# A change to a kernel

A Trainium2 kernel in raw Bass. Each change is traced through the code before it is run; then its result is given, and at the end why.

## The inputs

From the reference program:

~~~python
D_MODEL = 1024
BATCH = 1
SEQ = 1024
DEPTH = 1
DEC_BATCH = 8
DEC_SEQ = 4
PAST_LEN = 4096
PAGE_SIZE = 128
POOL_WINDOWS = (2, 4, 8, 16)
N_POOL_GROUPS = len(POOL_WINDOWS)
POOL_WIDTH = D_MODEL // 2
POOL_GROUP = POOL_WIDTH // N_POOL_GROUPS
POOL_HIST = max(POOL_WINDOWS) - 1
ATTN_GROUPS = ((128, 1), (512, 4), (2048, 16))
N_ATTN_GROUPS = len(ATTN_GROUPS)
HEAD_DIM = 64
HEADS_PER_GROUP = D_MODEL // 256
GROUP_WIDTH = HEADS_PER_GROUP * HEAD_DIM
ROPE_THETA = 10000.0
QB = 128
D_FF = 11 * D_MODEL // 4
CONV_W = 3
RMS_EPS = 1e-6
GATE_OFF = POOL_WIDTH + 3 * N_ATTN_GROUPS * GROUP_WIDTH
IN_WIDTH = GATE_OFF + 2 * D_MODEL
kernel_name = 'hybrid_pool_dilated_attn_convffn_step'
_drawn_inputs = setup_inputs
def setup_inputs(seed: int = 0) -> dict:
    key = jax.random.key(seed)
    ks = iter(jax.random.split(key, 32))
    def nrm(shape, scale):
        return scale * jax.random.normal(next(ks), shape, jnp.float32)
    wb = [min(w, PAST_LEN) for w, _ in ATTN_GROUPS]
    kvs = (DEPTH, DEC_BATCH)
    hd = (HEADS_PER_GROUP, HEAD_DIM)
    return {
        'x_prompt': nrm((BATCH, SEQ, D_MODEL), 1.0),
        'x_sample': nrm((DEC_BATCH, DEC_SEQ, D_MODEL), 1.0),
        'state_pool': nrm((DEPTH, DEC_BATCH, POOL_HIST, POOL_WIDTH), 1.0),
        'cache_k_w128': nrm(kvs + (wb[0],) + hd, 1.0),
        'cache_v_w128': nrm(kvs + (wb[0],) + hd, 1.0),
        'cache_k_w512': nrm(kvs + (wb[1],) + hd, 1.0),
        'cache_v_w512': nrm(kvs + (wb[1],) + hd, 1.0),
        'cache_k_w2048': nrm(kvs + (wb[2],) + hd, 1.0),
        'cache_v_w2048': nrm(kvs + (wb[2],) + hd, 1.0),
        'state_ffn_conv': nrm((DEPTH, DEC_BATCH, CONV_W - 1, 2 * D_FF), 1.0),
        'norm_mix_pre': 1.0 + nrm((DEPTH, D_MODEL), 0.05),
        'norm_mix_post': 1.0 + nrm((DEPTH, D_MODEL), 0.05),
        'norm_ffn_pre': 1.0 + nrm((DEPTH, D_MODEL), 0.05),
        'norm_ffn_post': 1.0 + nrm((DEPTH, D_MODEL), 0.05),
        'w_in': nrm((DEPTH, D_MODEL, IN_WIDTH), D_MODEL ** -0.5),
        'b_gate': nrm((DEPTH, 2 * D_MODEL), 0.1),
        'pool_w': nrm((DEPTH, N_POOL_GROUPS, POOL_GROUP, POOL_GROUP), POOL_GROUP ** -0.5),
        'pool_scale': 1.0 + nrm((DEPTH, POOL_WIDTH), 0.1),
        'w_branch_pool': nrm((DEPTH, POOL_WIDTH, D_MODEL), POOL_WIDTH ** -0.5),
        'w_branch_attn': nrm((DEPTH, GROUP_WIDTH, D_MODEL), GROUP_WIDTH ** -0.5),
        'w_out': nrm((DEPTH, D_MODEL, D_MODEL), D_MODEL ** -0.5),
        'ffn_w_up': nrm((DEPTH, D_MODEL, 2 * D_FF), D_MODEL ** -0.5),
        'ffn_conv_w': nrm((DEPTH, CONV_W, 2 * D_FF), CONV_W ** -0.5),
        'ffn_conv_b': nrm((DEPTH, 2 * D_FF), 0.02),
        'ffn_w_down': nrm((DEPTH, D_FF, D_MODEL), D_FF ** -0.5),
    }
def setup_inputs(seed=0):
    import zlib
    import numpy as np
    out = dict(_drawn_inputs(seed))
    spreads = {}
    factors = {'ffn_conv_b': 3.542}
    for name, (base, spread) in spreads.items():
        noise = np.random.default_rng([zlib.crc32(name.encode()), seed]).standard_normal(out[name].shape)
        drawn = base * np.exp(spread * noise) if base else spread * noise
        out[name] = __import__('jax').numpy.asarray(drawn.astype(out[name].dtype))
    for name, factor in factors.items():
        out[name] = (out[name] * factor).astype(out[name].dtype)
    return out
~~~

## The kernel

This version passes the check below. Parts that the changes do not touch are left out, as marked.

~~~python
from contextlib import ExitStack
import numpy as np
import concourse.bass as bass
from concourse import mybir
F32 = mybir.dt.float32
F32R = mybir.dt.float32r
ALU = mybir.AluOpType
ACT = mybir.ActivationFunctionType
AX_X = mybir.AxisListType.X
P = 128
D = 1024
KC = D // P
TP = 1024
NB, NT = 8, 4
TS = NB * NT
T = TP + TS
PAST = 4096
NH, DH = 4, 64
GW = NH * DH
WINDOWS = ((128, 1), (512, 4), (2048, 16))
NG = len(WINDOWS)
QKV = 3 * GW
POOLS = (2, 4, 8, 16)
PW = 512
HIST = 15
GATE = PW + NG * QKV
F = 2816
FC = F // P
SCALE = DH ** -0.5
EPS = 1e-6
NTILE = 9
LAST = T - P
OWN = P - TS
NBLK = 3
BW = T // NBLK
HALF, BH, HK = T // 2, T // 4, KC // 2
ORDER = (0, 4, 1, 5, 2, 6, 3, 7, 8)
U0 = NG * 8
# ... lines 39 to 42 left out
STRIDE = (1, 4, 8)
# ... lines 44 to 52 left out
    both = np.concatenate([cos, -sin, sin], axis=1)
    rows = np.stack([first_token(g, u) + STRIDE[g] * np.arange(P) for g in range(NG) for u in range(NU)]
                    + [np.tile(np.arange(TP, T), P // TS)])
# ... lines 56 to 69 left out
def build(nc, io):
    ctx = ExitStack()
    with ctx:
# ... lines 73 to 75 left out
        def at(offset):
            place = [base + offset]
            def sb(name, shape, dt=F32):
                t = nc.alloc_sbuf_tensor_at(name, shape, dt, offset=place[0])
                place[0] += -(-4 * int(np.prod(shape[1:])) // 64) * 64
                assert place[0] <= nc.sbuf_usable_end, name
                return t
            sb.end = lambda: place[0] - base
            return sb
        sb = at(0)
# ... lines 86 to 88 left out
        eps = sb("eps", [P, 1])
# ... lines 90 to 95 left out
        pss = sb("pss", [P, 2, NTILE])
        prms = sb("prms", [P, 2, NTILE])
        prstd = sb("prstd", [P, 2, NTILE])
        PNAT = sb.end()
# ... lines 100 to 109 left out
        TW = sb.end()
# ... lines 111 to 113 left out
        HT = sb.end()
        hT_hi = sb("hT_hi", [P, KC, T], F32R)
        hT_lo = sb("hT_lo", [P, KC, T], F32R)
        V = sb.end()
        sb = at(TW)
# ... lines 119 to 122 left out
        sb = at(V)
        xnat = sb("xnat", [P, NTILE, D])
        X_END = sb.end()
        sb = at(V)
# ... lines 127 to 132 left out
        sb = at(X_END)
# ... lines 134 to 140 left out
        sb = at(W_END)
# ... lines 142 to 146 left out
        Y = X_END
        sb = at(Y)
        poolT_hi = sb("poolT_hi", [P, 4, T], F32R)
        poolT_lo = sb("poolT_lo", [P, 4, T], F32R)
        Z = sb.end()
        merged = sb("merged", [P, KC, T])
        SPT = sb.end()
# ... lines 154 to 160 left out
        sb, sb_ = at(PNAT), at(SPT)
        vnat = [sb(f"vnat{s}", [P, GW]) for s in range(3)] + [sb_("vnat3", [P, GW])]
        assert sb.end() <= SAT_END and sb_.end() <= SPT_END
        sb = at(Z)
# ... lines 165 to 174 left out
        sb = at(PM)
# ... lines 176 to 178 left out
        sb = at(Z)
# ... lines 180 to 182 left out
        sb = at(Y)
# ... lines 184 to 189 left out
        sb = at(V)
# ... lines 191 to 202 left out
        sb = at(V)
# ... lines 204 to 214 left out
        sb = at(V)
# ... lines 216 to 221 left out
        sb = at(HT)
# ... lines 223 to 229 left out
        sb = at(Z + 4 * KC * T)
# ... lines 231 to 237 left out
        sb = at(HT)
        t_hi = {n: sb(f"t{n}_hi", [P, HK, HALF], F32R) for n in (1, 2, 3, 4)}
        t_sum = {1: h2_f[:, 0:HK, HALF:T], 2: h2_g[:, 0:HK, HALF:T], 3: h1[:, 0:HK, :], 4: h1[:, HK:KC, :]}
        t_lo = {1: h2_hi[:, 0:HK, HALF:T], 2: h2_lo[:, 0:HK, HALF:T], 3: h1_lo[:, 0:HK, :], 4: h1_lo[:, HK:KC, :]}
        RIGHT = {1: (h2_hi[:, 0:HK, 0:HALF], h2_lo[:, 0:HK, 0:HALF]), 2: (h2_hi[:, HK:KC, 0:HALF], h2_lo[:, HK:KC, 0:HALF]),
                 3: (h2_hi[:, HK:KC, HALF:T], h2_lo[:, HK:KC, HALF:T]), 4: (t_hi[4], t_lo[4]), 5: (t_hi[1], t_lo[1]),
# ... lines 244 to 256 stand in the diff
        chist = sb("chist", [P, 2, P])
        ctail = [sb(f"ctail{i}", [P, 2 + 2 * NB]) for i in range(2)]
        cnat = sb("cnat", [2 + 2 * NB, 2, P])
        assert sb.end() <= V
        u3 = at(XB)("u3", [P, 2, BH])
        ws_sum = [at(XB + 4 * D + 4 * HK * P * i)(f"ws_sum{i}", [P, HK, P]) for i in range(4)]
        sb = at(XB + 3 * 4 * D)
# ... lines 264 to 266 left out
        u2 = at(PNAT)("u2", [P, 2, BH])
        sb = at(Z + 4 * KC * T)
        cacc.append(sb("cacc1", [P, CW_]))
        cgel = sb("cgel", [P, CW_])
# ... lines 271 to 292 stand in the diff
        os_ = nc.dram_tensor("os", (NG, TP, OW), F32, kind="Internal").ap()
        ats = nc.dram_tensor("ats", (TS * NH, DH), F32, kind="Internal").ap()
        acts = nc.dram_tensor("acts", (F, T), F32, kind="Internal").ap()
        x2s = nc.dram_tensor("x2s", (T, D), F32, kind="Internal").ap()
# ... lines 297 to 302 left out
        w_dn = io["ffn_w_down"][0].rearrange("(k p) n -> k p n", p=P)
        yp, ys = io["y_prompt"][0], io["y_sample"].rearrange("b t d -> (b t) d")
# ... lines 305 to 314 left out
        def tokens(x, g, u, k):
            t0, step = first_token(g, u), STRIDE[g]
# ... lines 317 to 334 left out
        def tile_of(n):
            return (TP, TS) if n == 8 else (n * P, P)
# ... lines 337 to 346 left out
        x_in = [sem(f"x_in{n}") for n in range(4)]
        gain_in = sem("gain_in")
# ... lines 349 to 370 left out
        a_scored = sem("a_scored")
# ... lines 372 to 430 left out
        o_ss = sem("o_ss")
        o_rms = sem("o_rms")
# ... lines 433 to 441 left out
        act_ready = sem("act_ready")
        act_out = [sem(f"act_out{s}") for s in range(2)]
        ctail_done = sem("ctail_done")
        ctail_t = sem("ctail_t")
        cnat_done = sem("cnat_done")
        cnat_out = sem("cnat_out")
        wd_in = [sem(f"wd_in{s}") for s in range(4)]
        wd_hi_done = sem("wd_hi_done")
        wd_lo_done = sem("wd_lo_done")
        wd_used = sem("wd_used")
        f_mm = sem("f_mm")
        f_step = sem("f_step")
        f_free = sem("f_free")
        y_ready = sem("y_ready")
        y_out = [sem(f"y_out{s}") for s in range(3)]
        state_out = sem("state_out")
# ... lines 458 to 463 stand in the diff
        WQ0 = (16 * 14, 16 * NB * NG)
        PAIR_GP, PAIR_GA, PAIR_UP = 2, 10, 14
# ... lines 466 to 470 left out
        def _(sp):
            def load_x(i):
                n = ORDER[i]
                dst, rows = (xb[i % 4][0:TS, :], xs) if n == 8 else (xb[i % 4][:, :], xp[n * P:n * P + P])
# ... lines 475 to 483 left out
            def load_qw(g, part, k):
                q, width = g * 16 + 8 * part + k, (GW, 2 * GW)[part]
                c0 = PW + g * QKV + (2 * GW, 0)[part]
# ... lines 487 to 641 left out
            for i, n in enumerate(ORDER):
                t0, rows = tile_of(n)
# ... lines 644 to 651 left out
            def shift(dst, src):
                sp.dma_start(dst, src).then_inc(cache_out, 16)
            with sp.Fori(0, NB) as b:
                for a, name in ((0, "k"), (1, "v")):
                    load_up(b * 2 + (a + 1))
                    load_history(b * 2 + (a + 1))
                    for g, (w, _) in enumerate(WINDOWS):
                        shift(outs[name, g, "s"][bass.ds(b, 1), 0:w - NT, :], caches[g][a][bass.ds(b, 1), NT:w, :])
            shift(io["pool_s"][0, :, 0:HIST - NT, :], io["state_pool"][0, :, NT:HIST, :])
# ... lines 661 to 707 stand in the diff
                sp.wait_ge(zr_out[s], zr_stored(2 * NTILE + 6 + s))
            sp.wait_ge(v_out, 16)
# ... lines 710 to 713 left out
            sp.wait_ge(cnat_out, 32 * FC)
        @block.gpsimd
        def _(pool):
            pool.memset(eps[:, :], EPS).then_inc(pool_set, 1)
# ... lines 718 to 822 left out
            def store(i, x, more=True):
                f = i * 2 + x
                pool.wait_ge(act_ready, f + 1)
                pool.dma_start(acts[bass.ds(f * P, P), :], cact[x][:, :]).then_inc(act_out[x], 16)
                if more:
                    sums(f + 2)
                pool.wait_ge(cnat_done, f + 1)
                pool.dma_start(cp[:, bass.ds(f, 1)].rearrange("r o a p -> r (o a) p"), cnat[0:2, :, :]).then_inc(cnat_out, 16)
                pool.dma_start(cs[:, bass.ds(f, 1)].rearrange("r o a p -> r (o a) p"), cnat[2:2 + 2 * NB, :, :])\
                    .then_inc(cnat_out, 16)
            sums(1)
            with pool.Fori(0, FC // 2 - 1) as i:
                for x in range(2):
# ... lines 836 to 841 stand in the diff
                pe.nop().then_inc(s, n)
            for s in ht_turned:
# ... lines 844 to 853 left out
            def sample_rows(bank, w_hi, w_lo, width, k):
                passes = (((2 * TS, smp[k // HK][:, k % HK, :], w_hi), (TS, smp[k // HK][:, k % HK, 0:TS], w_lo)))
# ... lines 856 to 1120 left out
            def turn_tails(f):
                pe.wait_ge(ctail_done, f * 2 + 2)
                pe.wait_ge(cnat_done, f)
                for a in range(2):
                    last = pe.transpose(PS[0:2 + 2 * NB, 7, a * P:(a + 1) * P], ctail[a][:, :], ident[:, :])
                last.then_inc(ctail_t, 1)
# ... lines 1127 to 1141 left out
            def up(f, r, first=False):
# ... lines 1143 to 1175 left out
                pe.wait_ge(c_out, f * 7 + (U0 + 2))
                product(5, q + 5, slot[5], 4).then_inc(p_done, 1)
                pe.wait_ge(c_out, f * 7 + (U0 + 4))
                product(3, q + 6, slot[6], 0).then_inc(p_done, 1)
            pe.wait_ge(ht_done[1], 7 + 2)
            up(0, 0, True)
            with pe.Fori(0, (FC - 2) // 4) as i:
                for r in range(1, 5):
# ... lines 1184 to 1227 stand in the diff
                act.nop().then_inc(s, n)
            credit(ss_done, 1)
            credit(sig_done, 1)
            def split_turned(u, n):
                t0, c0 = (TP, OWN) if n == 8 else (n * P, 0)
                bank = 2 + 2 * u + 2 * (n % 2)
                act.wait_ge(ht_turned[u], n + 1 + 2)
                act.activation(hT_hi[:, :, t0:t0 + P - c0],
                               PS[:, bank:bank + 2, :].rearrange("p b (c t) -> p (b c) t", t=P)[:, :, c0:P],
                               ACT.Copy).then_inc(ht_hi[u], 1)
# ... lines 1238 to 1245 left out
            def square(n):
                act.wait_ge(xr_in[n % 4], 16 * (n // 4 + 1 + (n == 8)))
                act.wait_ge(ss_done, n + 1)
                act.activation(junk[:, :], xr[n % 4][:, :], ACT.Square, accum_out=ss[:, 0, n:n + 1]).then_inc(ss_done, 1)
                act.wait_ge(ss_done, n + 2)
                act.activation(rms[:, 0, n:n + 1], ss[:, 0, n:n + 1], ACT.Sqrt, bias=eps[:, 0:1], scale=1.0 / D)\
                   .then_inc(rms_done[0], 1)
            def split_qw(g, part, k):
                width, dst = ((GW, wv_hi), (2 * GW, wqk_hi))[part]
# ... lines 1255 to 1458 left out
            def out_turned(i):
# ... lines 1460 to 1463 left out
                both = PS[:, bank:bank + 2, :].rearrange("p b (c t) -> p (b c) t", t=P)
# ... lines 1465 to 1501 left out
            act.wait_ge(p_done, U0 + 1)
            act.activation(p1[:, :, :], PS[:, 2:4, 0:BH], ACT.Copy).then_inc(u_out, 1)
# ... lines 1504 to 1506 left out
            act.wait_ge(ht_done[1], 9 + 2)
            split_t(2, 1)
# ... lines 1509 to 1522 stand in the diff
                if a:
                    act.wait_ge(act_ready, f)
                act.activation(cacc[a][:, 2:CW_], cext[a][:, 2:CW_], ACT.Identity, scale=taps[2][:, bass.ds(f + a * FC, 1)],
                               bias=cb[:, bass.ds(f + a * FC, 1)]).then_inc(conv0[a], 1)
            def tails(f):
                act.wait_ge(ctail_t, f)
                for a in range(2):
                    act.activation(ctail[a][:, 0:2], cext[a][:, TP:TP + 2], ACT.Copy)
                    act.activation(ctail[a][:, 2:2 + 2 * NB].rearrange("p (b t) -> p b t", t=2),
                                   cext[a][:, 2 + TP:CW_].rearrange("p (b t) -> p b t", t=6)[:, :, 4:6], ACT.Copy).then_inc(ctail_done, 1)
# ... lines 1533 to 1540 left out
            def up(f, r, first=False, last=False):
# ... lines 1542 to 1556 left out
                if not last:
                    act.wait_ge(wq_in[0][0], f * 16 + (WQ0[0] + 32))
                    split_weights(f * 7 + 7, (7 * r + 7) % 4, tw_stage[0][:, 0:HK, :])
                    act.wait_ge(wq_in[0][1], f * 16 + (WQ0[0] + 32))
                    split_weights(f * 7 + 8, (7 * r + 8) % 4, tw_stage[0][:, HK:KC, :])
# ... lines 1562 to 1569 stand in the diff
                for r in range(1, 5):
# ... lines 1571 to 1601 stand in the diff
                dve.nop().then_inc(s, n)
            credit(ht_done[0], 2)
# ... lines 1604 to 1613 left out
            def scale(u, n, tiles, gain):
# ... lines 1615 to 1617 left out
            def low(u, n):
                t0, c0 = (TP, OWN) if n == 8 else (n * P, 0)
# ... lines 1620 to 1998 left out
            dve.wait_ge(t_sums, TS0 + 6)
# ... lines 2000 to 2003 left out
            dve.wait_ge(pool_set, 2)
            for a in range(2):
# ... lines 2006 to 2024 stand in the diff
                dve.tensor_tensor(cext[0][:, 2:2 + HALF].rearrange("p (b t) -> p b t", b=2), PS[:, 0:2, 0:BH], p1[:, :, :],
                                  ALU.add).then_inc(c_out, 1)
            def with_p6(f):
                dve.wait_ge(p_done, f * 7 + (U0 + 3))
                dve.tensor_tensor(u2[:, :, :], PS[:, 4:6, 0:BH], p1[:, :, :], ALU.add).then_inc(c_out, 1)
            def with_p7(f):
                dve.wait_ge(p_done, f * 7 + (U0 + 4))
                dve.wait_ge(c_out, f * 7 + (U0 + 2))
                dve.tensor_tensor(u3[:, :, :], PS[:, 2:4, 0:BH], u2[:, :, :], ALU.add).then_inc(c_out, 1)
# ... lines 2034 to 2075 left out
            def up(f, r, first=False, last=False, pair=None):
# ... lines 2077 to 2097 left out
                if not last:
                    low_weights(f * 7 + 7, (7 * r + 7) % 4, tw_stage[0][:, 0:HK, :])
                c21(f)
# ... lines 2101 to 2107 stand in the diff
            up(0, 0, first=True)
            dve.wait_ge(x2_out, 16 * NTILE + U0)
            with dve.Fori(0, (FC - 2) // 4) as i:
# ... lines 2111 to 2153 stand in the diff
        _OUT += [(f"{_n}{_w}_p", (1, 1, min(_w, TP), NH, DH)), (f"{_n}{_w}_s", (1, NB, _w, NH, DH))]
_OUT += [("conv_p", (1, 1, 2, 2 * F)), ("conv_s", (1, NB, 2, 2 * F))]
def kernel(**inputs):
# ... lines 2157 to 2160 left out
    io = {name: nc.dram_tensor(f"in_{name}", a.shape, mybir.dt.from_np(a.dtype), kind="ExternalInput").ap()
          for name, a in arrays.items()}
    io.update({name: nc.dram_tensor(f"out_{name}", shape, F32, kind="ExternalOutput").ap() for name, shape in _OUT})
# ... lines 2164 to 2166 left out
~~~

## The check

Each version is built for the chip and then run in the instruction-level simulator with its race detector on. The run must end, and the outputs must be finite and agree with the reference within bounds. A version can fail by a data race, a semaphore race, a deadlock, NaN or inf, wrong values, a read of memory that it has not written, or a refusal by the build. The simulator fills memory that was never written with NaN and refuses most reads of bytes that still belong to an earlier tile. The race detector takes semaphore waits and drains, with what follows from them, as order. Queue order serves between TensorE's matmuls and transposes, except in the row-tile case below; on another engine it does not order a compute instruction's write after an earlier compute instruction's read, whatever the distance. It also counts as data races, when nothing orders them, two engines on one PSUM bank and 32-partition quadrant, reads included; two matmuls from different row tiles of one tiling mode into one bank and quadrant; and two Pool instructions in which different Q7 cores both read or both write the same 16 partitions, the cores being counted from each operand's start partition. A wait on an engine's compute instruction covers its earlier compute instructions. Most reads of SBUF or PSUM bytes last written under another tensor's name are refused, padding included.

## Change 1, to the kernel above

~~~diff
--- before.py
+++ after.py
@@ -244,13 +244,10 @@
                  6: (t_hi[2], t_lo[2]), 7: (t_hi[3], t_lo[3])}
         CW_ = 2 + TP + NB * 6
         HT2 = sb.end()
-        wd_hi = [sb("wd_hi0", [P, D], F32R), at(HT + 4 * HK * HALF)("wd_hi1", [P, D], F32R)]
-        wd_lo = [sb("wd_lo0", [P, D], F32R), at(HT + 4 * HK * HALF + 4 * D)("wd_lo1", [P, D], F32R)]
-        sb_ = at(HT + 2 * 4 * HK * HALF)
-        as_stage = [sb("as_stage0", [P, 3 * P]), sb_("as_stage1", [P, 3 * P])]
-        as_hi = [sb("as_hi0", [P, 3 * P], F32R), sb_("as_hi1", [P, 3 * P], F32R)]
-        as_lo = [sb("as_lo0", [P, 3 * P], F32R), sb_("as_lo1", [P, 3 * P], F32R)]
-        wd_stage = [at(TW + 4 * D * i)(f"wd_stage{i}", [P, D]) for i in range(2)]
+        dw_hi, dw_lo = [sb("dw_hi0", [P, 512], F32R)], [sb("dw_lo0", [P, 512], F32R)]
+        da_hi, da_lo = [sb("da_hi0", [P, 512], F32R)], [sb("da_lo0", [P, 512], F32R)]
+        ds = [sb("ds0", [P, 2, 512])]
+        C2 = at(HT2 + 3 * 4096)("C2", [P, 4, D])
         cext = [sb(f"cext{i}", [P, CW_]) for i in range(2)]
         cacc = [sb("cacc0", [P, CW_])]
         cact = [sb("cact0", [P, T])]
@@ -271,22 +268,73 @@
         RING = TW + 2 * 4 * KC * P
         wr_hi = [at(RING + 4 * KC * P * i)(f"wr_hi{i}", [P, HK, P], F32R) for i in range(4)]
         wr_lo = [at(RING + 4 * KC * P * i + 4 * HK * P)(f"wr_lo{i}", [P, HK, P], F32R) for i in range(4)]
-        for i, sb in ((2, at(Y)), (3, at(Z))):
-            wd_stage.append(sb(f"wd_stage{i}", [P, D]))
-            wd_hi.append(sb(f"wd_hi{i}", [P, D], F32R))
-            wd_lo.append(sb(f"wd_lo{i}", [P, D], F32R))
-            as_stage.append(sb(f"as_stage{i}", [P, 3 * P]))
-            as_hi.append(sb(f"as_hi{i}", [P, 3 * P], F32R))
-            as_lo.append(sb(f"as_lo{i}", [P, 3 * P], F32R))
-            assert sb.end() in (Y + 4 * HK * T, Z + 4 * HK * T)
-        sb, sb_ = at(Y + 4 * HK * T), at(Z + 4 * HK * T)
-        gfin = sb("gfin", [P, D])
-        ytmp = [sb(f"ytmp{i}", [P, D]) for i in range(3)]
-        fjunk = sb_("fjunk", [P, D])
-        fsum = sb_("fsum", [TS, D])
-        DOWN_ORDER = (0, 1, 2, 3, 4, 5, 8, 6, 7)
-        NWD, LATE = 4, 2
-        DOWN = [(G, f) for G in range(3) for f in range(FC)]
+        T_HI = [HT + 4 * HK * HALF * i for i in range(4)]
+        for i, sb in ((1, at(T_HI[1])), (2, at(T_HI[2]))):
+            dw_hi.append(sb(f"dw_hi{i}", [P, 512], F32R))
+            dw_lo.append(sb(f"dw_lo{i}", [P, 512], F32R))
+            da_hi.append(sb(f"da_hi{i}", [P, 512], F32R))
+            da_lo.append(sb(f"da_lo{i}", [P, 512], F32R))
+        ds += [at(o)(f"ds{i + 1}", [P, 2, 512]) for i, o in enumerate((T_HI[3], T_HI[3] + 4096, T_HI[0]))]
+        S_AT, C1_AT = V, V + 11 * 2048
+        RES_AT = [TW, TW + 4096, T_HI[0] + 4096, RING, RING + 3 * 4096, RING + 4096, HT2 + 3 * 4096 + 4 * 4096]
+        RES_AT += [Z + 4096 * i for i in range(8)] + [C1_AT + 4 * 4096 + 4096 * i for i in range(7)]
+        dw = [at(o)(f"dw{k}", [P, D]) for k, o in enumerate(RES_AT)]
+        dS = at(S_AT)("dS", [P, 11, 512])
+        C1 = at(C1_AT)("C1", [P, 4, D])
+        smp_raw = [at(PNAT + 2112)("smp_raw0", [P, 11, TS]), at(C1_AT + 4 * 4096 + 7 * 4096)("smp_raw1", [P, 11, TS])]
+        smp_d = [at(RING + 2 * 4096)("smp_d0", [P, 11, 2 * TS], F32R), at(Z + 9 * 4096)("smp_d1", [P, 11, 2 * TS], F32R)]
+        gfin = at(Z + 8 * 4096)("gfin", [P, D])
+        fjunk = at(RES_AT[0])("fjunk", [P, D])
+        xrow = [at(RES_AT[1 + i])(f"xrow{i}", [P, D]) for i in range(2)]
+        fs_pair = at(RES_AT[15])("fs_pair", [P, 2, D])
+        for e in range(4):
+            a, b = at(RES_AT[3 + 2 * e]), at(RES_AT[4 + 2 * e])
+            dw_hi.append(a(f"dw_hi{3 + e}", [P, 512], F32R))
+            dw_lo.append(a(f"dw_lo{3 + e}", [P, 512], F32R))
+            da_hi.append(b(f"da_hi{3 + e}", [P, 512], F32R))
+            da_lo.append(b(f"da_lo{3 + e}", [P, 512], F32R))
+        HK2, LATE = FC // 2, 4
+        PRODUCTS = (1, 2, 6, 7, 4, 5, 3)
+        SLOTS = []
+        for n in PRODUCTS:
+            for k in range(HK2):
+                SLOTS.append((n, k))
+                if n == 6 and k % 2 and k < 10:
+                    SLOTS.append((0, k // 2))
+                if n == 7 and k % 2 == 0:
+                    SLOTS.append((0, 5 + k // 2))
+        AT = {x: i for i, x in enumerate(SLOTS)}
+        STAGED = [x for x in SLOTS if x[0]]
+        STAGE = {x: i for i, x in enumerate(STAGED)}
+        stage_in, filled = {}, [0, 0, 0, 0]
+        for x in STAGED:
+            filled[STAGE[x] % 4] += 32 if x[0] in (1, 2) else 16
+            stage_in[x] = filled[STAGE[x] % 4]
+        SUMS = [("T1", k) for k in range(HK2)] + [(c, k) for k in range(HK2) for c in ("S1", "T4a")]
+        SUMS += [(c, k) for k in range(HK2) for c in ("S2", "T2")] + [(c, k) for k in range(HK2) for c in ("S3", "T3")]
+        SUMS += [("T4b", k) for k in range(HK2)] + [("Sa", k) for k in range(HK2)] + [("Sb", k) for k in range(HK2)]
+        FREED = [(n, i) for n in PRODUCTS[1:] for i in range(4) for x in range(2 if n == 5 else 1)]
+        def ring(x):
+            return 3 + x[1] - (HK2 - LATE) if x[0] == 3 and x[1] >= HK2 - LATE else AT[x] % 3
+        def operands(x):
+            n, k = x
+            st = ds[STAGE[x] % 4] if n else None
+            low, high = slice(0, 512), slice(512, D)
+            return {0: (dw[k][:, high], dw[HK2 + k][:, high]) if n == 0 else None,
+                    1: (dw[k][:, low], st[:, 0, :]) if n == 1 else None,
+                    2: (dw[HK2 + k][:, low], st[:, 0, :]) if n == 2 else None,
+                    3: (dw[HK2 + k][:, high], dS[:, k, :]),
+                    4: (dw[HK2 + k][:, low], st[:, 0, :]) if n == 4 else None,
+                    5: (dw[k][:, low], dS[:, k, :]),
+                    6: (st[:, 1, :], st[:, 0, :]) if n == 6 else None,
+                    7: (st[:, 1, :], st[:, 0, :]) if n == 7 else None}[n]
+        FINAL = (8, 4, 5, 6, 7, 0, 1, 2, 3)
+        def finished(n):
+            if n == 8:
+                return fs_pair[0:TS, :, 0:512]
+            return (C1 if n < 4 else C2)[:, n % 4, :].rearrange("p (b c) -> p b c", b=2)
+        def in_halves(x):
+            return x.rearrange("p (b c) -> p b c", b=2)
         PS = ctx.enter_context(nc.psum_tensor("PS", [P, 8, 512], F32))
         zs = nc.dram_tensor("zs", (NG, TS, QKV), F32, kind="Internal").ap()
         zv = nc.dram_tensor("zv", (NG - 1, TP, GW), F32, kind="Internal").ap()
@@ -458,6 +506,14 @@
         cache_out = sem("cache_out")
         w_sum, w_hi, w_lo, p_done, u_out, c_out = a_max, a_qkT, a_negm, a_turned, a_exp, a_out
         t_step, t_hi_done, t_lo_done, x2_out = a_scored, a_pT_lo, a_pv, a_pT
+        d_sum, D0 = w_sum, 4 * FC + U0
+        FREE0 = FC + U0
+        def summed_at(c, k):
+            return D0 + SUMS.index((c, k)) + 1
+        def freed_at(n, i):
+            return len(FREED) - FREED[::-1].index((n, i))
+        def smp_in(h):
+            return wq_in[0][h], FC * 16 + WQ0[0] + 16
         HALF_TILES = [i for i, n in enumerate(ORDER) if n * P + P > HALF]
         t_sums, TS0 = a_pT_hi, 2 * NU
         wq_in = ((tw_in[0], tw_in[1]), (sk_in[0], sk_in[1]))
@@ -661,47 +717,79 @@
             with sp.Fori(2 * NB, FC - 1) as f:
                 load_up(f + 1)
                 load_history(f + 1)
-            def load_down(q):
-                G, f = DOWN[q]
-                slot, c0 = q % NWD, 3 * P * G
-                wide = min(3 * P, T - c0)
-                if q >= NWD:
-                    sp.wait_ge(wd_lo_done, q - NWD + 1)
-                if G == 0:
+            def load_smp(h):
+                sp.dma_start(smp_raw[h][:, :, :], acts[h * HK2 * P:(h + 1) * HK2 * P, TP:T].rearrange("(k p) t -> p k t", p=P)).then_inc(smp_in(h)[0], 16)
+            def load_s(g):
+                a, b = 4 * g, min(4 * g + 4, HK2)
+                sp.dma_start(dS[:, a:b, :], acts[a * P:b * P, TP // 2:TP].rearrange("(k p) t -> p k t", p=P)).then_inc(x_in[g], 16)
+            def load_down(x):
+                n, k = x
+                u = STAGE[x]
+                st, signal = ds[u % 4], wd_in[u % 4]
+                if u >= 4:
+                    m, l = STAGED[u - 4]
+                    sp.wait_ge(wd_lo_done, AT[STAGED[u - 4]] + 1)
+                    if m in (2, 3, 5):
+                        sp.wait_ge(d_sum, summed_at({2: "S1", 3: "Sb", 5: "Sa"}[m], l))
+                f = k + (HK2 if n in (2, 4, 3) else 0)
+                if n == 2:
                     sp.wait_ge(act_out[f % 2], 16 * (f // 2 + 1))
-                sp.dma_start(wd_stage[slot][:, :], w_dn[f]).then_inc(wd_in[slot], 16)
-                sp.dma_start(as_stage[slot][:, 0:wide], acts[f * P:f * P + P, c0:c0 + wide]).then_inc(wd_in[slot], 16)
+                if n in (1, 2):
+                    sp.dma_start(dw[f][:, :], w_dn[f]).then_inc(signal, 16)
+                if n in (2, 7):
+                    sp.dma_start(st[:, :, :], acts[f * P:f * P + P, 0:TP].rearrange("p (b t) -> p b t", b=2)).then_inc(signal, 16)
+                else:
+                    half = TP // 2 if n == 4 else 0
+                    sp.dma_start(st[:, 0, :], acts[f * P:f * P + P, half:half + TP // 2]).then_inc(signal, 16)
             sp.wait_ge(w_lo, 7 * FC - 5 + U0)
             sp.wait_ge(w_sum, 4 * FC + U0)
-            load_down(0)
-            sp.wait_ge(p_done, 7 * FC - 4 + U0)
-            load_down(2)
+            for i in range(2):
+                sp.wait_ge(act_out[i], 16 * 6)
+            load_down((1, 0))
+            load_smp(0)
             sp.wait_ge(w_lo, 7 * FC - 2 + U0)
-            sp.wait_ge(p_done, 7 * FC - 3 + U0)
-            load_down(1)
+            sp.wait_ge(p_done, 7 * FC - 2 + U0)
+            load_down((1, 1))
             sp.wait_ge(p_done, 7 * FC - 1 + U0)
-            load_down(3)
+            load_down((1, 2))
+            load_down((1, 3))
             sp.wait_ge(p_done, 7 * FC + U0)
+            load_down((1, 4))
+            load_s(0)
+            load_down((1, 5))
+            sp.wait_ge(cnat_out, 32 * FC)
+            load_down((1, 6))
+            load_s(1)
+            load_down((1, 7))
+            sp.wait_ge(c_out, 7 * FC + U0)
+            load_s(2)
+            for i in range(2):
+                sp.wait_ge(act_out[i], 16 * (FC // 2))
+            load_smp(1)
+            load_down((1, 8))
             sp.dma_start(gfin[:, :], io["norm_ffn_post"][0].partition_broadcast(P)).then_inc(gain_in, 16)
+            def load_row(i):
+                n = FINAL[i]
+                t0, rows = tile_of(n)
+                if i >= 2:
+                    sp.wait_ge(y_ready, i - 1)
+                else:
+                    sp.wait_ge(wd_lo_done, AT[5, 1 + i] + 1)
+                sp.dma_start(xrow[i % 2][0:rows, :], x2s[t0:t0 + rows, :]).then_inc(wq_in[1][i % 2], 16)
             def store_y(i):
-                n = DOWN_ORDER[i]
+                n = FINAL[i]
                 sp.wait_ge(y_ready, i + 1)
-                dst, part = (ys, slice(0, TS)) if n == 8 else (yp[n * P:n * P + P], slice(0, P))
-                sp.dma_start(dst, ytmp[i % 3][part, :]).then_inc(y_out[i % 3], 16)
-            for q in range(NWD, len(DOWN)):
-                load_down(q)
-                if q == 8:
-                    for i in range(2):
-                        sp.wait_ge(act_out[i], 16 * (FC // 2))
-                    for i in range(2):
-                        rows = x2s[i * TP // 2:(i + 1) * TP // 2, :].rearrange("(n p) d -> p n d", p=P)
-                        sp.dma_start(xnat[:, 4 * i:4 * i + 4, :], rows).then_inc(x_in[i], 16)
-                    sp.dma_start(xnat[0:TS, 8, :], x2s[TP:T, :]).then_inc(x_in[2], 16)
-                if q % FC == 8 and q > FC:
-                    for x in range(3):
-                        store_y(3 * (q // FC - 1) + x)
-            for n in range(6, NTILE):
-                store_y(n)
+                dst = ys if n == 8 else yp[n * P:n * P + P]
+                sp.dma_start(in_halves(dst), finished(n)).then_inc(y_out[i % 3], 16)
+            for x in STAGED[9:]:
+                load_down(x)
+                if x == (3, 5):
+                    load_row(0)
+                    load_row(1)
+            for i in range(NTILE):
+                store_y(i)
+                if i + 2 < NTILE:
+                    load_row(i + 2)
             for s in range(3):
                 sp.wait_ge(y_out[s], 16 * 3)
             for s in range(3):
@@ -836,6 +924,50 @@
                     store(i, x)
             for x in range(2):
                 store(FC // 2 - 1, x, False)
+            low, high = slice(0, 512), slice(512, D)
+            def down_sum(c, k, out, a, b, op):
+                if SUMS.index((c, k)):
+                    pool.wait_ge(d_sum, summed_at(c, k) - 1)
+                pool.tensor_tensor(out, a, b, op).then_inc(d_sum, 1)
+            def staged(n, k):
+                pool.wait_ge(wd_in[STAGE[n, k] % 4], stage_in[n, k])
+                return ds[STAGE[n, k] % 4]
+            for k in range(HK2):
+                pool.wait_ge(wd_lo_done, AT[1, k] + 1)
+                down_sum("T1", k, dw[k][:, low], dw[k][:, high], dw[k][:, low], ALU.subtract)
+            for k in range(HK2):
+                st = staged(2, k)
+                pool.wait_ge(x_in[k // 4], 16 * (4 if k < 4 else 3))
+                down_sum("S1", k, dS[:, k, :], dS[:, k, :], st[:, 1, :], ALU.add)
+                pool.wait_ge(wd_lo_done, AT[2, k] + 1)
+                down_sum("T4a", k, dw[HK2 + k][:, low], dw[HK2 + k][:, low], dw[k][:, low], ALU.add)
+            for k in range(HK2):
+                st = staged(6, k)
+                down_sum("S2", k, st[:, 0, :], dS[:, k, :], st[:, 0, :], ALU.subtract)
+                down_sum("T2", k, st[:, 1, :], dw[HK2 + k][:, high], dw[k][:, low], ALU.subtract)
+            for k in range(HK2):
+                st = staged(7, k)
+                down_sum("S3", k, st[:, 0, :], st[:, 0, :], st[:, 1, :], ALU.subtract)
+                down_sum("T3", k, st[:, 1, :], dw[HK2 + k][:, high], dw[k][:, high], ALU.subtract)
+            for k in range(HK2):
+                down_sum("T4b", k, dw[HK2 + k][:, low], dw[HK2 + k][:, high], dw[HK2 + k][:, low], ALU.subtract)
+            for k in range(HK2):
+                st = staged(5, k)
+                pool.wait_ge(wd_lo_done, AT[5, k] + 1)
+                down_sum("Sa", k, dS[:, k, :], dS[:, k, :], st[:, 0, :], ALU.subtract)
+            def scale_rows(i):
+                rows = finished(FINAL[i])
+                pool.wait_ge(o_ss, 9 + i + 1)
+                pool.tensor_tensor(rows, rows, in_halves(gfin[:, :]), ALU.mult).then_inc(t_sums, 1)
+            for k in range(HK2):
+                st = staged(3, k)
+                down_sum("Sb", k, dS[:, k, :], st[:, 0, :], dS[:, k, :], ALU.subtract)
+                if k == 6:
+                    pool.wait_ge(gain_in, 64)
+                    scale_rows(1)
+                elif k == 8:
+                    scale_rows(2)
+            scale_rows(3)
         @block.tensor
         def _(pe):
             def credit(s, n):
@@ -1184,44 +1316,59 @@
                     up(i * 4 + r, r % 4)
             up(FC - 1, (FC - 1) % 4)
             pe.wait_ge(c_out, 7 * FC - 1 + U0)
-            for G in range(3):
-                tiles = [(3 * G + x, (3 * G + x) % 4, x * P) for x in range(3)]
-                def part(f, n, pair, t0):
-                    slot, rows = (G * FC + f) % NWD, tile_of(n)[1]
-                    if n == 8:
-                        passes = ((2 * TS, wd_hi), (TS, wd_lo))
-                        for j, (both, w) in enumerate(passes if f < FC - 1 else passes[::-1]):
-                            for b in range(2):
-                                mm = pe.matmul(PS[0:both, 2 * pair + b, :], as_hi[slot][:, t0:t0 + both], w[slot][:, b * 512:(b + 1) * 512],
-                                               start=(f == 0 and j == 0), stop=(f == FC - 1 and j == 1))
-                        return mm
-                    for j, (x, w) in enumerate(((as_hi, wd_hi), (as_hi, wd_lo), (as_lo, wd_hi))):
-                        for b in range(2):
-                            mm = pe.matmul(PS[0:rows, 2 * pair + b, :], x[slot][:, t0:t0 + rows], w[slot][:, b * 512:(b + 1) * 512],
-                                           start=(f == 0 and j == 0), stop=(f == FC - 1 and j == 2))
-                    return mm
-                for f in range(FC - LATE):
-                    pe.wait_ge(wd_lo_done, G * FC + f + 1)
-                    for n, pair, t0 in [tiles[1], tiles[2], tiles[0]] if G == 0 else tiles:
-                        if f == 0 and n == 0:
+            def tile_part(x, i):
+                n, k = x
+                r, bank = ring(x), (4 * PRODUCTS.index(n) + i) % 6
+                for j, (a, w) in enumerate(((da_hi, dw_hi), (da_hi, dw_lo), (da_lo, dw_hi))):
+                    mm = pe.matmul(PS[:, bank, :], a[r][:, i * P:(i + 1) * P], w[r][:, :],
+                                   start=(k == 0 and j == 0), stop=(k == HK2 - 1 and j == 2))
+                return mm
+            def sample_part(bank, f, w_hi_, w_lo_, first, last):
+                passes = ((2 * TS, w_hi_), (TS, w_lo_))
+                for j, (both, w) in enumerate(passes[::-1] if last else passes):
+                    mm = pe.matmul(PS[0:both, bank, :], smp_d[f // HK2][:, f % HK2, 0:both], w[:, :],
+                                   start=(first and j == 0), stop=(last and j == 1))
+                return mm
+            def bank_free(n, i):
+                p = PRODUCTS.index(n)
+                q, l = (p - 1, i - 2) if i >= 2 else (p - 2, i + 2)
+                if q == 0:
+                    pe.wait_ge(u_out, FREE0 + l + 1)
+                elif q > 0:
+                    pe.wait_ge(f_free, freed_at(PRODUCTS[q], l))
+            for x in SLOTS[:-LATE]:
+                n, k = x
+                r = ring(x)
+                pe.wait_ge(wd_lo_done, AT[x] + 1)
+                if n == 0:
+                    if k == 0:
+                        pe.wait_ge(cnat_done, FC)
+                    sample_part(7, k, dw_hi[r], dw_lo[r], k == 0, False)
+                    sample_part(7, HK2 + k, da_hi[r], da_lo[r], False, k == HK2 - 1).then_inc(wd_used, 1)
+                    continue
+                for i in (2, 3, 0, 1) if n == 1 else range(4):
+                    if k == 0:
+                        if n == 1 and i == 0:
                             pe.wait_ge(c_out, 7 * FC + U0)
-                        if f == 0 and n == 3:
-                            pe.wait_ge(cnat_done, FC)
-                        if f == 0 and n >= 4:
-                            pe.wait_ge(f_free, n - 3)
-                        mm = part(f, n, pair, t0)
-                    mm.then_inc(wd_used, 1)
-                    if G == 0 and f == 2:
-                        turn_tails(FC - 1)
-                late = [tiles[DOWN_ORDER[3 * G + x] - 3 * G] for x in range(3)]
-                for x, (n, pair, t0) in enumerate(late):
-                    for f in range(FC - LATE, FC):
-                        pe.wait_ge(wd_lo_done, G * FC + f + 1)
-                        mm = part(f, n, pair, t0)
-                        if x == 2:
-                            mm.then_inc(wd_used, 1)
-                        elif f == FC - 1:
-                            mm.then_inc(f_mm, 1)
+                        bank_free(n, i)
+                    mm = tile_part(x, i)
+                    if k == HK2 - 1 and i < 3 and n != 1:
+                        mm.then_inc(f_mm, 1)
+                if n < 3:
+                    if k == 0:
+                        pe.wait_ge(w_lo, 7 * FC + U0 + n)
+                    mm = sample_part(6, k + (HK2 if n == 2 else 0), dw_hi[r], dw_lo[r], n == 1 and k == 0, n == 2 and k == HK2 - 1)
+                mm.then_inc(wd_used, 1)
+                if n == 1 and k == 2:
+                    turn_tails(FC - 1)
+            for i in range(4):
+                for x in SLOTS[-LATE:]:
+                    pe.wait_ge(wd_lo_done, AT[x] + 1)
+                    mm = tile_part(x, i)
+                    if i == 3:
+                        mm.then_inc(wd_used, 1)
+                if i < 3:
+                    mm.then_inc(f_mm, 1)
         @block.scalar
         def _(act):
             def credit(s, n):
@@ -1509,14 +1656,31 @@
             act.wait_ge(t_sums, TS0 + 6)
             for n in (3, 4, 1):
                 split_t(n, 1)
-            def split_down(q):
-                slot = q % NWD
-                wide = min(3 * P, T - 3 * P * DOWN[q][0])
-                act.wait_ge(wd_in[slot], 32 * (q // NWD + 1))
-                if q >= NWD:
-                    act.wait_ge(wd_used, q - NWD + 1)
-                act.activation(wd_hi[slot][:, :], wd_stage[slot][:, :], ACT.Copy)
-                act.activation(as_hi[slot][:, 0:wide], as_stage[slot][:, 0:wide], ACT.Copy).then_inc(wd_hi_done, 1)
+            def split_down(x):
+                n, k = x
+                r = ring(x)
+                if n in (1, 2, 4):
+                    act.wait_ge(wd_in[STAGE[x] % 4], stage_in[x])
+                for c in {4: ("T4b",), 5: ("S1", "T1"), 7: ("T3",), 6: ("T2",), 3: ("Sb",)}.get(n, ()):
+                    act.wait_ge(d_sum, summed_at(c, k))
+                if r == 1 and AT[x] == 1:
+                    act.wait_ge(p_done, 7 * FC - 4 + U0)
+                if r == 2 and AT[x] == 2:
+                    act.wait_ge(p_done, 7 * FC - 3 + U0)
+                if r >= 3:
+                    act.wait_ge(wd_lo_done, AT[5, HK2 - 1] + 1)
+                elif AT[x] >= 3:
+                    act.wait_ge(wd_used, AT[x] - 2)
+                w, a = operands(x)
+                act.activation(dw_hi[r][:, :], w, ACT.Copy)
+                act.activation(da_hi[r][:, :], a, ACT.Copy).then_inc(wd_hi_done, 1)
+            def split_smp(h):
+                if h == 0:
+                    act.wait_ge(p_done, 7 * FC - 3 + U0)
+                else:
+                    act.wait_ge(act_ready, FC)
+                act.wait_ge(*smp_in(h))
+                act.activation(smp_d[h][:, :, 0:TS], smp_raw[h][:, :, :], ACT.Copy).then_inc(w_hi, 1)
             def conv_start(f, a):
                 act.wait_ge(cedge, f + 1)
                 act.wait_ge(c_out, f * 7 + (U0 + 7 - a))
@@ -1562,8 +1726,9 @@
                     act.wait_ge(w_sum, f * 4 + (U0 + 6))
                     split_weights(f * 7 + 9, (7 * r + 9) % 4, ws_sum[1][:, :, :])
                 else:
-                    split_down(0)
-                    split_down(1)
+                    split_down(SLOTS[0])
+                    split_smp(0)
+                    split_down(SLOTS[1])
                 conv_start(f, 1)
             up(0, 0, first=True)
             with act.Fori(0, (FC - 2) // 4) as i:
@@ -1571,31 +1736,35 @@
                     up(i * 4 + r, r % 4)
             up(FC - 1, (FC - 1) % 4, last=True)
             conv_start(FC - 1, 0)
-            split_down(2)
+            split_down(SLOTS[2])
             tails(FC - 1)
-            split_down(3)
             gelu(FC - 1)
             tails_out(FC - 1)
-            for G in range(3):
-                for q in range(max(G * FC + 2, 4), min((G + 1) * FC + 2, len(DOWN))):
-                    split_down(q)
-                for x in range(3):
-                    i = 3 * G + x
-                    n = DOWN_ORDER[i]
-                    pair = n % 4
-                    rows = tile_of(n)[1]
-                    src = PS[0:rows, 2 * pair:2 * pair + 2, :].rearrange("p b n -> p (b n)")
-                    if n == 8:
-                        act.wait_ge(t_step, U0 + 12)
-                        src = fsum[:, :]
-                    elif x < 2:
-                        act.wait_ge(f_mm, 2 * G + x + 1)
-                    else:
-                        act.wait_ge(wd_used, (G + 1) * FC)
-                    act.activation(fjunk[0:rows, :], src, ACT.Square, accum_out=pss[0:rows, 1, n:n + 1]).then_inc(o_ss, 1)
-                    act.wait_ge(o_ss, 9 + i + 1)
-                    act.activation(prms[0:rows, 1, n:n + 1], pss[0:rows, 1, n:n + 1], ACT.Sqrt, bias=eps[0:rows, 0:1],
-                                   scale=1.0 / D).then_inc(o_rms, 1)
+            def square(i):
+                n = FINAL[i]
+                rows = tile_of(n)[1]
+                if n == 8:
+                    act.wait_ge(t_step, U0 + 12)
+                    act.wait_ge(wd_lo_done, AT[5, 0] + 1)
+                else:
+                    act.wait_ge(f_free, freed_at(5 if n >= 4 else 3, n % 4))
+                act.activation(in_halves(fjunk[0:rows, :]), finished(n), ACT.Square, accum_out=pss[0:rows, 1, n:n + 1]).then_inc(o_ss, 1)
+                act.wait_ge(o_ss, 9 + i + 1)
+                act.activation(prms[0:rows, 1, n:n + 1], pss[0:rows, 1, n:n + 1], ACT.Sqrt, bias=eps[0:rows, 0:1],
+                               scale=1.0 / D).then_inc(o_rms, 1)
+            for s_, x in enumerate(SLOTS[3:], 3):
+                split_down(x)
+                if x == (1, 6):
+                    split_smp(1)
+                if x == (2, 1):
+                    act.wait_ge(act_out[1], 16 * (FC // 2))
+                    act.wait_ge(wd_used, AT[1, HK2 - 1] + 1)
+                    for i in range(4):
+                        act.activation(C1[:, i, 512:D], PS[:, i, :], ACT.Copy).then_inc(u_out, 1)
+                if x[0] == 3 and 3 <= x[1] < 8:
+                    square(x[1] - 3)
+            for i in range(5, NTILE):
+                square(i)
         @block.vector
         def _(dve):
             def credit(s, n):
@@ -2006,19 +2175,15 @@
                 dve.memset(cext[a][:, 0:2], 0.0)
             def samples(x, width):
                 return x.rearrange("p (b t) -> p b t", t=width)
-            def low_down(q):
-                slot = q % NWD
-                wide = min(3 * P, T - 3 * P * DOWN[q][0])
-                dve.wait_ge(wd_hi_done, q + 1)
-                dve.tensor_tensor(wd_lo[slot][:, :], wd_stage[slot][:, :], wd_hi[slot][:, :].bitcast(F32), ALU.subtract)
-                late = wide < 3 * P
-                whole = wide - TS if late else wide
-                last = dve.tensor_tensor(as_lo[slot][:, 0:whole], as_stage[slot][:, 0:whole], as_hi[slot][:, 0:whole].bitcast(F32),
-                                         ALU.subtract)
-                if late:
-                    last = dve.tensor_tensor(as_hi[slot][:, wide:wide + TS], as_stage[slot][:, whole:wide],
-                                             as_hi[slot][:, whole:wide].bitcast(F32), ALU.subtract)
-                last.then_inc(wd_lo_done, 1)
+            def low_down(x):
+                r = ring(x)
+                dve.wait_ge(wd_hi_done, AT[x] + 1)
+                w, a = operands(x)
+                dve.tensor_tensor(dw_lo[r][:, :], w, dw_hi[r][:, :].bitcast(F32), ALU.subtract)
+                dve.tensor_tensor(da_lo[r][:, :], a, da_hi[r][:, :].bitcast(F32), ALU.subtract).then_inc(wd_lo_done, 1)
+            def low_smp(h):
+                dve.wait_ge(w_hi, 7 * FC + U0 + 1 + h)
+                dve.tensor_tensor(smp_d[h][:, :, TS:2 * TS], smp_raw[h][:, :, :], smp_d[h][:, :, 0:TS].bitcast(F32), ALU.subtract).then_inc(w_lo, 1)
             def c11(f):
                 dve.wait_ge(p_done, f * 7 + (U0 + 2))
                 dve.wait_ge(u_out, f + (U0 + 1))
@@ -2101,7 +2266,8 @@
                 if not last:
                     low_weights(f * 7 + 8, (7 * r + 8) % 4, tw_stage[0][:, HK:KC, :])
                 else:
-                    low_down(0)
+                    low_down(SLOTS[0])
+                    low_smp(0)
                 c22(f)
                 if not last:
                     low_weights(f * 7 + 9, (7 * r + 9) % 4, ws_sum[1][:, :, :])
@@ -2111,43 +2277,86 @@
                 for r in range(1, 5):
                     up(i * 4 + r, r % 4, pair=(i * 2 + (r - 1) // 2, (r - 1) % 2))
             up(FC - 1, (FC - 1) % 4, last=True, pair=(FC // 2 - 1, 0))
-            low_down(1)
+            low_down(SLOTS[1])
             c12(FC - 1)
             near(FC - 1, 1)
-            low_down(2)
+            low_down(SLOTS[2])
             far(FC - 1, 1)
             near(FC - 1, 0)
-            low_down(3)
             far(FC - 1, 0)
             gated_up(FC // 2 - 1, 1)
+            def evict(n, i):
+                p = PRODUCTS.index(n)
+                bank = PS[:, (4 * p + i) % 6, :]
+                left, right = C1[:, i, 0:512], C1[:, i, 512:D]
+                if i < 3:
+                    dve.wait_ge(f_mm, 3 * (p - 1) + i + 1)
+                else:
+                    dve.wait_ge(wd_used, AT[n, HK2 - 1] + 1)
+                if FREED.index((n, i)):
+                    dve.wait_ge(f_free, FREED.index((n, i)))
+                if n == 2:
+                    dve.tensor_tensor(left, bank, right, ALU.add).then_inc(f_free, 1)
+                elif n in (6, 3):
+                    dve.tensor_tensor(right, bank, right, ALU.add).then_inc(f_free, 1)
+                elif n == 7:
+                    dve.tensor_tensor(C2[:, i, 512:D], bank, right, ALU.add).then_inc(f_free, 1)
+                elif n == 4:
+                    dve.tensor_tensor(C2[:, i, 0:512], C2[:, i, 512:D], bank, ALU.subtract).then_inc(f_free, 1)
+                else:
+                    dve.tensor_tensor(C2[:, i, 512:D], bank, C2[:, i, 512:D], ALU.add).then_inc(f_free, 1)
+                    dve.tensor_tensor(right, bank, right, ALU.add).then_inc(f_free, 1)
+            def fold():
+                dve.wait_ge(wd_lo_done, AT[4, 5] + 1)
+                both = PS[0:2 * TS, 6:8, :]
+                dve.tensor_copy(finished(8), both[TS:2 * TS, :, :]).then_inc(t_step, 1)
+                dve.wait_ge(t_step, U0 + 11)
+                dve.tensor_tensor(finished(8), both[0:TS, :, :], finished(8), ALU.add).then_inc(t_step, 1)
+            def scale_rows(i):
+                rows = finished(FINAL[i])
+                dve.wait_ge(o_ss, 9 + i + 1)
+                dve.tensor_tensor(rows, rows, in_halves(gfin[0:tile_of(FINAL[i])[1], :]), ALU.mult).then_inc(f_step, 1)
+            steps_f = [0]
+            def finish(i):
+                n = FINAL[i]
+                rows = tile_of(n)[1]
+                if i in (1, 2, 3):
+                    dve.wait_ge(t_sums, TS0 + 8 + i)
+                else:
+                    scale_rows(i)
+                    steps_f[0] += 1
+                dve.wait_ge(o_rms, 9 + i + 1)
+                dve.reciprocal(prstd[0:rows, 1, n:n + 1], prms[0:rows, 1, n:n + 1]).then_inc(f_step, 1)
+                steps_f[0] += 1
+                dve.wait_ge(f_step, steps_f[0])
+                dve.wait_ge(wq_in[1][i % 2], FC * 16 + WQ0[1] + 16 * (i // 2 + 1))
+                dve.scalar_tensor_tensor(finished(n), finished(n), prstd[0:rows, 1, n:n + 1], in_halves(xrow[i % 2][0:rows, :]),
+                                         ALU.mult, ALU.add).then_inc(y_ready, 1)
+            dve.wait_ge(cnat_done, FC)
+            for x in SLOTS[3:]:
+                low_down(x)
+                n, k = x
+                if x == (1, 6):
+                    low_smp(1)
+                if x == (6, 1):
+                    dve.wait_ge(u_out, FREE0 + 4)
+                if k == 1 and n in PRODUCTS[2:]:
+                    if n == 4:
+                        for i in range(2):
+                            dve.wait_ge(act_out[i], 16 * (FC // 2))
+                    for i in range(4):
+                        evict(PRODUCTS[PRODUCTS.index(n) - 1], i)
+                if x == (4, 7):
+                    fold()
+                if n == 3 and k >= 5 and k < 9:
+                    finish(k - 5)
             dve.wait_ge(gain_in, 64)
-            for G in range(3):
-                for q in range(max(G * FC + 2, 4), min((G + 1) * FC + 2, len(DOWN))):
-                    low_down(q)
-                for x in range(3):
-                    i = 3 * G + x
-                    n = DOWN_ORDER[i]
-                    pair = n % 4
-                    rows = tile_of(n)[1]
-                    src = PS[0:rows, 2 * pair:2 * pair + 2, :].rearrange("p b n -> p (b n)")
-                    if n == 8:
-                        dve.wait_ge(f_mm, 2 * G + x + 1)
-                        dve.tensor_copy(fsum[:, :], PS[TS:2 * TS, 2 * pair:2 * pair + 2, :].rearrange("p b n -> p (b n)")).then_inc(t_step, 1)
-                        dve.wait_ge(t_step, U0 + 11)
-                        dve.tensor_tensor(fsum[:, :], src, fsum[:, :], ALU.add).then_inc(t_step, 1)
-                        src = fsum[:, :]
-                    dve.wait_ge(o_ss, 9 + i + 1)
-                    if G:
-                        dve.wait_ge(y_out[x], 16 * G)
-                    dve.tensor_tensor(ytmp[x][0:rows, :], src, gfin[0:rows, :], ALU.mult).then_inc(f_free, 1)
-                    dve.wait_ge(o_rms, 9 + i + 1)
-                    dve.reciprocal(prstd[0:rows, 1, n:n + 1], prms[0:rows, 1, n:n + 1]).then_inc(f_step, 1)
-                    dve.wait_ge(f_step, i + 1)
-                    dve.wait_ge(f_free, i + 1)
-                    if n % 4 == 0:
-                        dve.wait_ge(x_in[n // 4], 16 * (4 if n == 0 else 3))
-                    dve.scalar_tensor_tensor(ytmp[x][0:rows, :], ytmp[x][0:rows, :], prstd[0:rows, 1, n:n + 1], xnat[0:rows, n, :],
-                                             ALU.mult, ALU.add).then_inc(y_ready, 1)
+            finish(4)
+            evict(3, 0)
+            for i in range(5, NTILE):
+                if i < NTILE - 1:
+                    evict(3, i - 4)
+                finish(i)
 _OUT = [("y_prompt", (1, TP, D)), ("y_sample", (NB, NT, D)), ("pool_p", (1, 1, HIST, PW)), ("pool_s", (1, NB, HIST, PW))]
 for _w, _ in WINDOWS:
     for _n in "kv":
~~~

### Trace

1. Hunks in order.
 - Allocation 1: `wd_*`/`as_*` become `dw_*`, `da_*`, `ds`; `C2` is laid at `HT2 + 3 * 4096`.
 - Allocation 2: rings, `RES_AT` (22 `dw` places), `dS`, `C1`, `smp_*`, `gfin`, `xrow`, `fs_pair`, plus the SLOTS, SUMS and FREED tables.
 - Semaphore bases: `D0`, `FREE0`, `smp_in`.
 - SP: new loads, row loads and stores.
 - Pool: `down_sum`, `scale_rows`.
 - PE: seven products over banks 0 to 5, samples in 6 and 7.
 - ACT: `split_down(x)`, `split_smp`, C1 copies, `square(i)`.
 - DVE: `low_down(x)`, `low_smp`, `evict`, `fold`, `finish`.

2. Is the algebra right? With A11 and A12 the first token half, `S1` = A21+A22, `S2` = S1−A11, `S3` = A11−A21, and `Sb` = A12−S2. `T1` = B12−B11, `T2` = B22−T1, `T3` = B22−B12, and T4a then T4b give B22−(B21+T1). The evictions give C11 = P1+P2, U2 = P1+P6, U3 = U2+P7, C21 = U3−P4, C22 = U3+P5 and C12 = U2+P5+P3. These are the right blocks with the right signs. `Sa` rebuilds S2 in `dS` only after `wd_lo_done, AT[5, k] + 1`. The values hold.

3. Are banks reused safely? `(4 * p + i) % 6` puts P1 in 0–3, P2 in 4,5,0,1 and P6 in 2,3,4,5. For P2 with i = 2, `bank_free` waits `u_out, FREE0 + 1`, the ACT copy of bank 0. For P6 with i = 2, it waits `f_free` for P2's tile 0, bank 4. Banks 4 and 5 of P2 follow `c_out, 7 * FC + U0`. Bank 6 first gets samples after that same wait, and the lines that last read bank 6 in `up` are left out. Bank 7 waits `cnat_done, FC`. No printed collision results.

4. Do staging counts meet their waits? Products 1 and 2 issue two DMAs per stage (32), the others one (16), as `filled` counts. Stage 4 waits `wd_lo_done` of stage 0. Slots used by 2, 5 or 3 also wait for S1, Sa or Sb, which read them. The waits are for full totals, with the next load on a semaphore issued only after its slot is consumed.

5. Is a cycle possible? Pool's S1 0 needs stage (2,0), whose slot wants an earlier low split. ACT's C1 copy at (2,1) waits `wd_used, AT[1, 10] + 1` = 11, and PE completes (1,10) without anything later from ACT. DVE's evict at (6,1) waits on P2, which PE finishes before P6's blocked banks. Pool's `scale_rows(1)` after Sb 6 wants `square(1)`, which ACT issues after (3,4), needing no Pool sum after Sb 4. No cycle appears.

6. Late rings and samples. `ring((3,7))` = 3, over dw3 and dw4. ACT waits for `AT[5, HK2 - 1] + 1`, after every low half of dw0–dw10 is consumed; their high halves went in P7 and the slot-0 samples. `fs_pair` takes only the low halves of dw15 and dw16, freed by `AT[4, 5] + 1`, while B22 stays in the high halves. `fold` has one PSUM input per DVE instruction, as the Trainium skill's PSUM page requires. `steps_f` and `f_step` agree: 2 after `finish(0)`, 3 after `finish(1)`.

7. Places freed by the up loop. Ring 1 lies on t_hi[2] and waits `p_done` 7·FC−4; ring 2 on t_hi[3] waits 7·FC−3. ds1 and ds2 on t_hi[4] wait 7·FC−2; ds3 and dw2 on t_hi[1] wait 7·FC−1. With q = 147, the last weight slots are 3, 0, 1 for q+4, q+5, q+6, so dw3 on slot 0 after 7·FC−1 and dw5 on slot 1 after 7·FC are in order. smp_d0 on slot 2 waits 7·FC−3, the product that used it.

8. dw6 at HT2 + 28672, to 32768: whose bytes are these? From HT2: four 2048-byte rings and the 4096-byte ds0 give 12288. cext is 1074·4 = 4296, padded to 4352, twice: 20992. cacc0 ends at 25344. cact0 is 1056·4 = 4224, so it spans 25344 to 29568. chist ends at 30592, the ctails at 30848, cnat at 31872. So dw6 covers chist, ctail, cnat and also the last 896 bytes of cact0 (columns 832 to 1055).

9. Who last reads cact0? Pool's `pool.dma_start(acts[...], cact[x][:, :]).then_inc(act_out[x], 16)` with f = 20, x = 0. Its completion is `act_out[0]` = 16·11 = 176. Before `load_down((1, 6))`, SP has waited `act_out[i], 16 * 6` = 96, `p_done, 7 * FC + U0`, and `cnat_out, 32 * FC`. Stage 6 adds `wd_lo_done` 3. The full wait, `act_out[i], 16 * (FC // 2)`, stands only after `load_down((1, 7))` and `load_s(2)`.

10. Does `cnat_out` at 32·FC carry it? The f = 21 cnat DMAs follow on the same queue, after `act_ready` 22 and `cnat_done` 22. Those show that the f = 20 store was issued, not that it has read its source. The Trainium skill's DMA page says that a later DMA's completion does not mean that an earlier one's other engines are done. Could DVE carry it? Writing cact[1] for f = 21 concerns `act_out[1]`, and the body of `gated_up` is left out. ACT's `act_out[1]` wait before C1 comes later and is the other parity. DVE's wait for both comes at (4,1). No printed wait orders the f = 20 store's read before the dw6 write.

11. Neighbours of that spot. C2 covers cext, cacc0 and most of cact0, but its first write, evict(7), follows DVE's full `act_out` waits. gfin covers cacc1, yet loads after the full wait. smp_d1 covers cacc1 and cgel, and `act_ready, FC` guards it. Only dw6 comes before its guard.

12. Weighing: algebra, banks, counts and slots hold, so wrong values or a hang are unlikely. The unordered pair is dw6's load against the f = 20 store of cact0. It stands on every schedule unless the detector takes Pool's DMA queue as ordered or an omitted line waits on `act_out[0]`. The forecast is a data race, held with moderate confidence.

Verdict before the run: it fails with a data race (chance of passing: 45 in 100).

### Result

The version passed the check. It also gave the right result on a Trainium2 chip.

## Why change 1 passed

A near version failed with a data race:

~~~text
RaceCondition: Single-core race (core 0)
WRITE(fs_pair_279) without proper synchronization with prior op READ(dw16_263) which is DVE instruction #1497, but this WRITE is only synchronized with DVE instructions through #1496.
Prior Instruction I-12856 : DVE TensorTensor wait:S[wd_hi_done]>=61 out=[dt.float32r@dw_lo0_205_set:[[512, 128], [1, 512]]] in=[dt.float32@dw16_263_set:[[1024, 128], [1, 512]], dt.float32@dw_hi0_204_set:[[512, 128], [1, 512]]] op=AluOpType.subtract 
Current Instruction I-12864 : DVE TensorCopy out=[dt.float32@fs_pair_279_set:[[2048, 32], [1024, 2], [1, 512]]] in=[dt.float32@PS_set+134144:[[4096, 32], [1, 1024]]]  update:S[a_scored]++1
~~~

From that version to this one:

~~~diff
--- before.py
+++ after.py
@@ -769,6 +769,4 @@
             load_down((1, 8))
             sp.dma_start(gfin[:, :], io["norm_ffn_post"][0].partition_broadcast(P)).then_inc(gain_in, 16)
-            for x in STAGED[9:]:
-                load_down(x)
             def load_row(i):
                 n = FINAL[i]
@@ -784,6 +782,9 @@
                 dst = ys if n == 8 else yp[n * P:n * P + P]
                 sp.dma_start(in_halves(dst), finished(n)).then_inc(y_out[i % 3], 16)
-            load_row(0)
-            load_row(1)
+            for x in STAGED[9:]:
+                load_down(x)
+                if x == (3, 5):
+                    load_row(0)
+                    load_row(1)
             for i in range(NTILE):
                 store_y(i)
@@ -2307,4 +2308,5 @@
                     dve.tensor_tensor(right, bank, right, ALU.add).then_inc(f_free, 1)
             def fold():
+                dve.wait_ge(wd_lo_done, AT[4, 5] + 1)
                 both = PS[0:2 * TS, 6:8, :]
                 dve.tensor_copy(finished(8), both[TS:2 * TS, :, :]).then_inc(t_step, 1)
~~~

The easiest place to break is the overlay of `fs_pair` on dw15 and dw16. `fold()` runs on DVE after `low_down((4, 7))`, and its `tensor_copy` into `finished(8)` overwrites the low halves that `low_down` reads for (4, 4) and (4, 5). By the check's stated rule, queue order on DVE does not order a write after an earlier read.

The passing line is `dve.wait_ge(wd_lo_done, AT[4, 5] + 1)`. Products 1, 2, 6 and 7 with the sample slots fill 11 + 11 + 16 + 17 = 55 slots, so AT[4, 5] is 60 and the wait is for 61. The increment sits on the second subtract of (4, 5), and a wait covers its engine's earlier instructions, so the dw16 read is covered, and dw15's before it.

The near version lacks that line. Its message names exactly this pair: the read of `dw16_263` under `wd_hi_done` >= 61, and the write of `fs_pair_279`, synchronized only through #1496 when the read is #1497. Only low halves are overwritten, so B22 stays in the high halves for product 3.

dw6 over cact0 is likely ordered by `cnat_out, 32 * FC`, as explained below; no message names that pair.

The trace in hindsight. Step 10 is the wrong step. It said of the full `cnat_out` that it shows only that the f = 20 store "was issued", citing the DMA page. That warning concerns a later DMA on few engines, the HWDGE k = 1 case. The cnat stores are `pool.dma_start`, so SWDGE. The same page says that there all 16 engines post the +1 whatever the shape, and that each is a strongly ordered write landing after every earlier write of that engine. The f = 20 `acts` store is issued earlier on Pool, so `sp.wait_ge(cnat_out, 32 * FC)`, which stands before `load_down((1, 6))`, implies that it had finished. That the simulator's detector credits this same order is likely, not shown. The last sentence of step 11 and the forecast of step 12 rest on step 10 and fall with it.

Step 8's byte sums hold. Step 7's order holds; ds2 is loaded even later than it said, after `p_done, 7 * FC - 1 + U0`. Step 6 named the `AT[4, 5] + 1` guard, but gave it one clause and never noted that reader and writer share DVE, the riskiest pair.

To carry over. When a result buffer is laid over operands that the same DVE queue read shortly before, look for a wait or drain that covers that read. Before calling a Pool-issued DMA unordered, check whether a full count on a later Pool DMA already covers it through all 16 engines.
